# A change to a kernel

A Trainium2 kernel in raw Bass. Each change is traced through the code before it is run; then its result is given, and at the end why.

## The inputs

From the reference program:

~~~python
D_MODEL = 2048
BATCH = 1
SEQ = 256
DEPTH = 1
CTX_LEN = 256
GRID_W = 64
N_DIR = 2
D_MIX = D_MODEL
SSD_WIDTH = D_MIX // 2
GDN_WIDTH = D_MIX - SSD_WIDTH
SSD_HEAD_DIM = 64
SSD_HEADS = SSD_WIDTH // SSD_HEAD_DIM
SSD_GROUPS = 2
SSD_HEADS_PER_GROUP = SSD_HEADS // SSD_GROUPS
SSD_STATE = 128
SSD_CONV_DIM = SSD_WIDTH + 2 * SSD_GROUPS * SSD_STATE
GDN_HEAD_DIM = 128
GDN_HEADS = GDN_WIDTH // GDN_HEAD_DIM
GDN_CONV_DIM = 3 * GDN_WIDTH
CONV_K = 5
CHUNK = 128
EPS = 1e-6
OFF_XBC = D_MIX
OFF_DT = OFF_XBC + SSD_CONV_DIM
OFF_QKV = OFF_DT + N_DIR * SSD_HEADS
OFF_BETA = OFF_QKV + GDN_CONV_DIM
OFF_ALPHA = OFF_BETA + N_DIR * GDN_HEADS
IN_DIM = OFF_ALPHA + N_DIR * GDN_HEADS
DEPTH_2 = 2
ATTN_WIDTH = D_MODEL // 2
CONV_WIDTH = D_MODEL - ATTN_WIDTH
N_HEADS = 8
HEAD_DV = ATTN_WIDTH // N_HEADS
HEAD_DK = HEAD_DV // 2
N_CONV_GROUPS = 8
CONV_K_2 = 3
D_FF = 4 * D_MODEL
NUM_BUCKETS = 32
MAX_DISTANCE = 128
MAX_EXACT = NUM_BUCKETS // 2
Q_BLOCK = 128
NEG = -1e30
def setup_inputs(seed=0):
    out = dict(first_inputs(seed))
    for name, value in second_inputs(seed + 1).items():
        if name != "x":
            out[name + "_2"] = value
    return out
def setup_inputs(seed=0):
    import zlib
    import numpy as np
    out = dict(_drawn_inputs(seed))
    spreads = {}
    factors = {'conv_ssd_b': 4.064,
     'ssd_d': 2.739,
     'gdn_norm_w': 3.864,
     'q_norm_g_2': 7.083,
     'k_norm_g_2': 5.802,
     'lambda_q1_2': 2.673,
     'subln_g_2': 4.763}
    for name, (base, spread) in spreads.items():
        noise = np.random.default_rng([zlib.crc32(name.encode()), seed]).standard_normal(out[name].shape)
        drawn = base * np.exp(spread * noise) if base else spread * noise
        out[name] = jnp.asarray(drawn.astype(out[name].dtype))
    for name, factor in factors.items():
        out[name] = (out[name] * factor).astype(out[name].dtype)
    return out
~~~

## The kernel

This version passes the check below. Parts that the changes do not touch are left out, as marked.

~~~python
import math
import numpy as np
import concourse.bass as bass
from concourse import mybir
from contextlib import ExitStack
F32 = mybir.dt.float32
F32R = mybir.dt.float32r
ACT = mybir.ActivationFunctionType
ALU = mybir.AluOpType
AX = mybir.AxisListType
ds = bass.ds
P = 128
D = 2048
KT = D // P
L = 256
T = 512
C = T // P
ROW = 64
HG = 8
# ... lines 20 to 25 stand in the diff
DK = 64
BUCKETS = 32
# ... lines 28 to 35 stand in the diff
U_WOUT = U_SSD + 2 * TS
# ... lines 37 to 46 stand in the diff
N_CONST = KEEP + (6 + 2 * LEVELS) * P
DIST = 384
# ... lines 49 to 69 left out
    def put(name, k, a):
        at = CONST[name] + k * P
        out[:, at:at + P] = a
# ... lines 73 to 90 left out
def bucket_rows():
# ... lines 92 to 96 left out
    large = exact + (ratio * np.float32(BUCKETS - exact)).astype(np.int32)
# ... lines 98 to 103 stand in the diff
        self.n = c + i * (4 * groups)
        self.raw = c % RAW
        self.turn = c // RAW + i * groups
        self.slot = c % SPL
        self.bank = c % 2
    def ahead(self, k):
        return Unit(self.c + k, self.i, self.groups)
class Chain:
    def __init__(self, eng, sem):
        self.eng, self.sem, self.base, self.n = eng, sem, 0, 0
    def begin(self, i, per, start=0):
        self.before, self.per = self.base + self.n, per
        self.base, self.n = i * per + (self.before - start * per), 0
    def end(self, turns):
        assert self.n == self.per, f"{self.n} counted instructions in a turn, not {self.per}"
        self.base, self.n = self.before + turns * self.per, 0
    def add(self, instruction):
        instruction.then_inc(self.sem, 1)
        self.n += 1
    def wait(self):
        self.eng.wait_ge(self.sem, self.base + self.n)
    def link(self, instruction):
        self.add(instruction)
        self.wait()
def build(nc, stream, x_dram, const_dram, bucket_dram, par_dram, rel_dram, out_dram, scratch):
    ctx = ExitStack()
    with ctx:
        def sem(name):
            return ctx.enter_context(nc.semaphore(name))
        arena = ctx.enter_context(nc.sbuf_tensor("arena", [P, 53200], F32))
        top = {"at": 0}
        def put(name, cols, dt=F32, at=None):
            if at is None:
                at = top["at"]
                top["at"] = at + 4 * cols
            assert at + 4 * cols <= 4 * 53200, (name, at + 4 * cols - 4 * 53200)
            assert at % 32 == 0, (name, at)
            return nc.alloc_sbuf_tensor_at(name, [P, cols], dt, offset=ARENA0 + at)
        ARENA0 = nc.sbuf_base - 4 * 53200
        raw = [put(f"raw{r}", D) for r in range(RAW)]
        w_hi = [put(f"w_hi{s}", D, F32R) for s in range(SPL)]
        w_lo = [put(f"w_lo{s}", D, F32R) for s in range(SPL)]
        a_hi = put("a_hi", KT * T, F32R)
        a_lo = put("a_lo", KT * T, F32R)
        X_RES = top["at"]
# ... lines 149 to 151 left out
        by_dist = put("by_dist", DIST, at=4 * (RAW * D + 2 * SPL * D + 2 * KT * T + 16 + DIST))
        keep = put("keep", KEEP)
# ... lines 154 to 159 stand in the diff
        wk_s = put("wk_s", TS * 80)
        scans = top["at"]
        xr = put("xr", KT * T)
# ... lines 163 to 175 stand in the diff
        top["at"] = scans
        g_pad = [put(f"g_pad{j}", w) for j, w in enumerate((272, 528, 528))]
        g_acc = [put(f"g_acc{j}", w, at=X_RES + 4 * a) for j, (w, a) in enumerate(((264, 0), (520, 264), (520, 784)))]
# ... lines 179 to 204 left out
        s_C = put("s_C", 8 * P)
# ... lines 206 to 211 stand in the diff
        h_lo = put("h_lo", KT * L, F32R)
        mo = put("mo", KT * L, at=shared + 4 * KT * L)
        bias = put("bias", 2 * HEADS * L, at=4 * (RAW * D + 2 * SPL * D + KT * L))
# ... lines 215 to 232 left out
        psum = [ctx.enter_context(nc.psum_tensor(f"bank{k}", [P, 512], F32)) for k in range(8)]
        def K(name, k=0, w=P):
            at = CONST[name] + k * P
            return keep[:, at:at + w] if at < KEEP else masks[:, at - KEEP:at - KEEP + w]
        def par(name, k=0, w=1):
            at = PAR[name][0]
            return pars[:, ds(at + k, w)] if not isinstance(k, int) else pars[:, at + k:at + k + w]
        IDENT, ONES = K("ident"), K("ones")
# ... lines 241 to 247 stand in the diff
            vn_mm vn_ready s_mm s_ready o_mm osq_ready oss o_rs head_done bc_pad bc_conv bc_ready b_turned
# ... lines 249 to 254 left out
        S = {n: sem(n) for n in names}
        def split_act(act, u):
            act.wait_ge(raw_ready[u.raw], (u.turn + 1) * 16)
            if u.c >= SPL:
                act.wait_ge(unit_done, u.n - SPL + 1)
            act.copy(w_hi[u.slot][:], raw[u.raw][:]).then_inc(hi_ready, 1)
# ... lines 261 to 277 stand in the diff
            acc = psum[u.bank][:, 0:n]
            first, final = (order[0], order[-1]) if order else (0, KT - 1)
            for k in order or range(*part):
                if comes and k in comes[1]:
                    pe.wait_ge(comes[0], comes[1][k])
                wh, wl = (w[u.slot][:, k * P:(k + 1) * P] for w in (w_hi, w_lo))
                pe.matmul(acc, wh, lo[:, k, 0:n], start=(k == first), stop=False)
                pe.matmul(acc, wl, hi[:, k, 0:n], start=False, stop=False)
                last = pe.matmul(acc, wh, hi[:, k, 0:n], start=False, stop=(k == final))
            if part[1] == KT:
                last.then_inc(unit_done, 1)
        u_hi3, u_lo3 = (a[:].rearrange("p (k t) -> p k t", t=T) for a in (a_hi, a_lo))
        y_hi3, y_lo3 = (a[:, 0:KT * L].rearrange("p (k t) -> p k t", t=L) for a in (a_hi, a_lo))
        h_hi3, h_lo3 = (a[:].rearrange("p (k t) -> p k t", t=L) for a in (h_hi, h_lo))
        def leave(eng, k):
            eng.drain().then_inc(S["left"], 1)
            eng.wait_ge(S["left"], 4 * k)
        def d3(ap, n):
            return ap.rearrange("p (a b) -> p a b", b=n)
# ... lines 297 to 302 left out
        def bc(ap2, n):
            return ap2.unsqueeze(2).broadcast_to([P, ap2.shape[1], n])
# ... lines 305 to 307 left out
        def tiles(eng, g, per, body, own=None):
            if g == 0:
                with eng.Fori(0, 2) as i:
                    if own:
                        own.begin(i, per)
                    for t in range(2):
                        body(i, t, True)
                if own:
                    own.end(2)
            else:
                for t in range(4, TS):
                    body(0, t, t + 1 < TS)
# ... lines 320 to 330 left out
        def _(sp):
# ... lines 332 to 349 stand in the diff
                sp.dma_start(out_dram[q * 512:(q + 1) * 512, :].rearrange("(k p) t -> p k t", p=P),
                             d3(x_res[:, q * 4 * L:(q + 1) * 4 * L], L)).then_inc(S["out_done"], 16)
            sp.wait_ge(S["out_done"], 64)
            sp.wait_ge(S["rel_out"], 32)
        @block.gpsimd
        def _(pool):
            own = Chain(pool, S["pool_own"])
# ... lines 357 to 383 stand in the diff
            with pool.Fori(0, HG) as i:
                pool.wait_ge(S["s_ready"], i * 6 + 1)
                pool.tensor_copy(g_w[:], wk_g[:, ds(i * 48, 48)]).then_inc(S["gw_ready"], 1)
                pool.wait_ge(S["l_ready"], i + 1)
                for level in range(LEVELS):
# ... lines 389 to 392 left out
                    for d in range(2):
                        m = pool.tensor_tensor(d3(g_M[level % 2][:, d * 512:d * 512 + 512], P),
# ... lines 395 to 408 stand in the diff
            for e in range(1 + 2 * LAYERS):
# ... lines 410 to 414 left out
                src, ready, at = (mo, S["mo_ready"], 0) if e == 0 else (x_res, S["sx_upd"], (e - 1) * KT)
# ... lines 416 to 435 left out
        def _(pe):
# ... lines 437 to 447 left out
            pe.wait_ge(S["ld_par"], 32)
# ... lines 449 to 486 stand in the diff
                        unit_mm(pe, Unit(U_GDN + 4 + j, i), u_hi3, u_lo3, T if j in (1, 2) else L, part=(k0, k1))
# ... lines 488 to 531 left out
                for step in range(4):
# ... lines 533 to 549 left out
                    for d in range(2):
# ... lines 551 to 554 left out
                        if step < 3:
                            mm(psum[2 + d][:, 0:P], g_ke[:, b * P:(b + 1) * P], v, start=True, stop=True).then_inc(S["s_mm"], 1)
                        if step >= 2:
                            a = d * 2 + c
                            m = mm(psum[4][:, c * P:(c + 1) * P], v, g_A[:, a * P:(a + 1) * P],
                                   start=False, stop=(step == 3), skip_group_check=True)
                m.then_inc(S["o_mm"], 1)
# ... lines 562 to 573 stand in the diff
            unit_mm(pe, Unit(U_SSD + 1), u_hi3, u_lo3, L)
# ... lines 575 to 581 left out
            for g in range(2):
                def tile(i, t, more):
# ... lines 584 to 598 left out
# ... lines 599 to 604 stand in the diff
                        for c in range(2):
                            o = psum[7][e * 64:e * 64 + 64, c * P:(c + 1) * P]
                            for d in range(2):
# ... lines 608 to 611 left out
                                m = mm(o, s_H[:, s:s + 64], s_C[:, b * P:(b + 1) * P], start=False, stop=(d == 1),
                                       skip_group_check=True)
                    m.then_inc(S["y_mm"], 1)
                tiles(pe, g, 0, tile)
                pe.wait_ge(S["grp_sq"], g + 1)
# ... lines 617 to 623 stand in the diff
            pe.wait_ge(S["turned_ready"], 16)
            for k in range(8):
                if k >= 6:
                    pe.wait_ge(S["flip_read"], k - 5)
                mm(psum[2 + k % 6][:], K("flip"), turned[:, k * 512:(k + 1) * 512], start=True, stop=True).then_inc(S["flip_mm"], 1)
# ... lines 629 to 707 left out
        def _(act):
            own = Chain(act, S["act_own"])
            f = act.activation
            def root(out, in_, tmp, scale, last, bias=None):
                own.link(f(tmp, in_, ACT.Ln, bias=EPS_C, scale=scale))
# ... lines 713 to 761 stand in the diff
                bank = psum[v.bank]
                m = act.copy(rows4(g_pad[j][:, 2:PADW]), d3(bank[:, 0:L], ROW))
                if j:
                    m = act.copy(g_pad[j][:, PADW:PADW + L], bank[:, L:T])
                m.then_inc(S["pad_ready"], 1)
                split_act(act, v.ahead(2))
# ... lines 768 to 774 left out
            def head(i, more):
# ... lines 776 to 819 left out
                f(g_X[:, 0:L], psum[4][:, 0:L], ACT.Square).then_inc(S["osq_ready"], 1)
# ... lines 821 to 828 stand in the diff
            act.preload_act_table_set(LOG_EXP)
            with act.Fori(0, HG - 1) as i:
                own.begin(i, 3)
# ... lines 832 to 838 stand in the diff
                act.wait_ge(unit_done, u.n + 1)
# ... lines 840 to 873 left out
            for g in range(2):
                def tile(i, t, more):
# ... lines 876 to 878 left out
                    f(s_C[:, T:2 * T], psum[4][:], ACT.Exp).then_inc(S["s_exp"], 1)
# ... lines 880 to 883 left out
# ... lines 884 to 890 stand in the diff
            act.dma_start(d3(x_res[:], L), x_dram[:, 0:L].rearrange("(k p) t -> p k t", p=P)).then_inc(S["x_loaded"], 16)
            def projected4(i):
                for j in range(4):
                    u = Unit(U_WOUT + j, i)
                    act.wait_ge(unit_done, u.n + 1)
# ... lines 896 to 921 left out
            for l in range(LAYERS):
# ... lines 923 to 987 left out
                for kind, q in MLP_ORDER:
                    def turn_(i, j):
                        u = Unit(c + j, i)
                        if kind == "up":
                            at = (l * FQ + q) * KT + j + 1
                            act.wait_ge(unit_done, u.n + 1)
                            f(hbuf[:, (j % 2) * L:(j % 2) * L + L], psum[u.bank][:, 0:L], ACT.Relu).then_inc(S["relu_ready"], 1)
                            split_act(act, u.ahead(2))
# ... lines 996 to 1004 stand in the diff
            own = Chain(dve, S["dve_own"])
            tt, ts, stt = dve.tensor_tensor, dve.tensor_scalar, dve.scalar_tensor_tensor
            def conv(pad, acc, n, weight):
                own.link(ts(acc[:, 0:n], pad[:, 0:n], weight(0), None, ALU.mult))
                for k in range(1, TAPS):
                    m = stt(acc[:, 0:n], pad[:, k:k + n], weight(k), acc[:, 0:n], ALU.mult, ALU.add)
# ... lines 1011 to 1042 stand in the diff
            dve.wait_ge(S["sm_soft"], 1)
# ... lines 1044 to 1049 stand in the diff
                b = d3(psum[3][:, d * 192:d * 192 + 192], 48)
                dve.tensor_copy(cum3[:, :, d * 16:d * 16 + 16], b[:, :, d * 16:d * 16 + 16])
# ... lines 1052 to 1057 stand in the diff
                return wk_g[:].rearrange("p (h k d c) -> p h k d c", k=6, d=2, c=C)[:, :, kind]
# ... lines 1059 to 1064 left out
            for d in range(2):
# ... lines 1066 to 1068 left out
                tt(head_cols(3)[:, :, d], by_head(tm3[:, :, 64:80])[:, :, d], by_head(exp3[:, :, 32:48])[:, :, d], ALU.mult)
# ... lines 1070 to 1090 stand in the diff
                for d in range(2):
# ... lines 1092 to 1150 left out
                dve.wait_ge(S["o_rs"], i + 1)
# ... lines 1152 to 1166 stand in the diff
                dve.wait_ge(S["bc_pad"], j + 1)
                if j:
                    dve.wait_ge(S["bc_ready"], j)
                conv(s_pad, s_acc, 520 if j < 2 else 262,
                     lambda k: par("conv_ssd", (8 + j) * TAPS + k)).then_inc(S["bc_conv"], 1)
            def conv_tile(i, t):
# ... lines 1173 to 1178 stand in the diff
            for g in range(2):
                def tile(i, t, more):
# ... lines 1181 to 1191 left out
# ... lines 1192 to 1197 stand in the diff
                    for d in range(2):
                        own.add(dve.tensor_copy(s_H[:, d * 3 * P:(d * 3 + 1) * P], psum[5 + d][:, 0:P]))
                    for n in (1, 2):
                        own.wait()
# ... lines 1202 to 1221 left out
                    dve.wait_ge(S["y_mm"], i * 2 + (t + 1))
# ... lines 1223 to 1234 stand in the diff
                tt(a_lo[:, x], x_res[:, x], a_hi[:, x], ALU.subtract).then_inc(S["y_ready"], 1)
            lam = d3(par("lam", 0, LAYERS * 4 * DK), DK)
            own.link(tt(d3(b_s[:, 0:4 * DK], DK), lam[:, 0:8:2], lam[:, 1:8:2], ALU.mult))
            dve.tensor_reduce(small[:, 16:20], d3(b_s[:, 0:4 * DK], DK), AX.X, ALU.add).then_inc(S["lam_d"], 1)
# ... lines 1239 to 1265 left out
                def low(g):
                    dve.wait_ge(S["h_hi_ready"], e * 8 + g + 1)
                    tt(h_lo[:, g * T:(g + 1) * T], hbuf[:, (g % 2) * T:(g % 2) * T + T], h_hi[:, g * T:(g + 1) * T],
                       ALU.subtract).then_inc(S["h_ready2"], 1)
# ... lines 1270 to 1279 left out
            for l in range(LAYERS):
# ... lines 1281 to 1345 left out
                def add_to_x(i, c, j, signal):
                    u = Unit(c + j, i)
                    dve.wait_ge(unit_done, u.n + 1)
                    x = x_res[:, ds(i * (4 * L) + j * L, L)]
# ... lines 1350 to 1356 stand in the diff
# ... lines 1357 to 1360 left out
                for kind, q in MLP_ORDER:
                    def turn_(i, j):
                        if kind == "up":
# ... lines 1364 to 1367 left out
                            tt(a_lo[:, tile], hbuf[:, (2 + j % 2) * L:(3 + j % 2) * L], a_hi[:, tile], ALU.subtract
# ... lines 1369 to 1375 stand in the diff
def run(eng, turn, last):
    with eng.Fori(0, 3 if last else 4) as i:
        for j in range(4):
            turn(i, j)
    if last:
        for j in range(4):
            turn(3, j)
# ... lines 1383 to 1385 left out
def kernel(**inputs):
# ... lines 1387 to 1397 left out
    z, x, bc = columns(w_in[:, 0:2048]), columns(w_in[:, xbc:xbc + 1024]), columns(w_in[:, xbc + 1024:dt])
# ... lines 1399 to 1413 left out
    stream = np.concatenate(parts)
# ... lines 1415 to 1418 left out
    def par(name, v):
        at, w = PAR[name]
        assert v.shape == (P, w), (name, v.shape)
        pars[:, at:at + w] = v
# ... lines 1423 to 1456 left out
    scratch = [nc.dram_tensor("by_distance", (2 * HEADS, DIST), F32, kind="Internal").ap(),
               nc.dram_tensor("bias_table", (P, 2 * HEADS * L), F32, kind="Internal").ap()]
# ... lines 1459 to 1461 left out
~~~

## The check

Each version is built for the chip and then run in the instruction-level simulator with its race detector on. The run must end, and the outputs must be finite and agree with the reference within bounds. A version can fail by a data race, a semaphore race, a deadlock, NaN or inf, wrong values, a read of memory that it has not written, or a refusal by the build. The simulator fills memory that was never written with NaN and refuses most reads of bytes that still belong to an earlier tile.

## Change 1, to the kernel above

~~~diff
--- before.py
+++ after.py
@@ -20,6 +20,7 @@
 TS = 8
 TAPS = 5
 EPS = 1e-6
+SMALL_AT = 7776
 BIG = 1e30
 LEVELS = 7
 HEADS = 8
@@ -28,8 +29,9 @@
 LAYERS = 2
 LOG_EXP = "natural_log_exp_and_others"
 FQ = 4
+N_GATE = 16
 U_ADA = 0
-U_SMALL = 48
+U_SMALL = 48 - N_GATE
 U_GDN = U_SMALL + 1
 U_BC = U_GDN + 4 * HG
 U_SSD = U_BC + 4
@@ -37,10 +39,12 @@
 U_LAYER = U_WOUT + KT
 N_IN2 = 6 * HEADS
 N_LAYER = N_IN2 + KT + 2 * FQ * KT
-N_UNITS = U_LAYER + LAYERS * N_LAYER
+N_SEQ = U_LAYER + LAYERS * N_LAYER
+N_UNITS = N_SEQ + N_GATE
 RAW = 4
 SPL = 2
-EARLY = 8
+PAIRS = 4
+GATE_ROW = 32
 CONST = {"ident": 0, "ones": P, "flip": 2 * P, "blk": 3 * P, "sel": 4 * P}
 KEEP = 4 * P + 8
 CONST.update({"tri": KEEP, "pos": KEEP + 2 * P, "neg": KEEP + 4 * P, "level": KEEP + 6 * P})
@@ -98,6 +102,12 @@
     bucket = np.where(n < exact, n, np.minimum(large, BUCKETS - 1))
     bucket = np.where(dist < 0, BUCKETS, bucket)
     return (np.arange(BUCKETS + 1)[:, None] == bucket[None, :]).astype(np.float32)
+def ada_group(g):
+    return g // 2 + (4 if g % 2 == 0 else 0)
+def stream_row(n):
+    if not isinstance(n, int):
+        return n + N_GATE
+    return ada_group(n // 4) * 4 + n % 4 if n < U_SMALL else n + N_GATE
 class Unit:
     def __init__(self, c, i=0, groups=1):
         self.c, self.i, self.groups = c, i, groups
@@ -154,6 +164,7 @@
         pars = put("pars", (N_PAR + 7) // 8 * 8)
         mods = put("mods", 96)
         cols = put("cols", 8)
+        cs = put("cs", 2 * KT)
         shared = top["at"]
         masks = put("masks", N_CONST - KEEP)
         wk_g = put("wk_g", HG * 48)
@@ -163,13 +174,12 @@
         xsq = put("xsq", 2 * T)
         rs1 = put("rs1", T)
         ln1 = put("ln1", T)
-        mrow = put("mrow", 512)
-        cs = put("cs", 2 * KT)
+        mrow = [put(f"mrow{k}", 512, at=X_RES + 4 * 2048 * k) for k in range(2)]
         c4 = put("c4", 4 * KT, F32R)
         coef = put("coef", 2 * KT)
-        top["at"] = scans
-        sm = put("sm", T)
-        sm_e = put("sm_e", T)
+        sm = put("sm", T, at=X_RES + 4 * 3072)
+        sm_e = put("sm_e", T, at=X_RES + 4 * 3584)
+        top["at"] = scans + 4 * SMALL_AT
         tm = put("tm", C * P)
         gcum, gtot, gend, gexp, gdec = (put(n, C * 48) for n in ("gcum", "gtot", "gend", "gexp", "gdec"))
         gmul = put("gmul", 8)
@@ -206,6 +216,8 @@
         s_H = put("s_H", 6 * P)
         s_y = put("s_y", L)
         s_r = put("s_r", L)
+        gate_raw = [put("gate_raw0", 1024, at=shared + 4 * 6 * P), put("gate_raw1", 1024)]
+        gate_acc = put("gate_acc", 512, at=shared + 4 * (6 * P + 1024))
         top["at"] = shared
         h_hi = put("h_hi", KT * L, F32R)
         turned = put("turned", KT * L, at=shared)
@@ -241,7 +253,8 @@
         EPS_C, QS_C, ONE_C, ZERO_C = (cols[:, k:k + 1] for k in range(4))
         raw_ready = [sem(f"raw_ready{r}") for r in range(RAW)]
         hi_ready, lo_ready, unit_done = sem("hi_ready"), sem("lo_ready"), sem("unit_done")
-        names = """ld_par ld_x ld_masks ld_rel half_hi cols_set c_silu c_ready sq1 x_sq x_sq_used ss1 rs1_ready xr_ready
+        names = """ld_par ld_x ld_masks ld_rel cols_set c_silu c_ready sq0 sq0_used x_sq x_sq_used ss1 rs1_ready coef_set shift_set
+            gate_in gate_used gate_acc_ready gate_mm
             mrow_ready ada_cols u_f32 u_hi u_ready sm_lin sm_soft sm_mul sm_beta sm_turned tm_ready sm_sums
             sm_cum sm_exp left pads_set pad_ready conv_done gw_ready g_rows g_ss sq_ready gr_ready kn_ready gram
             dpre dexp tok_used l_ready aq_ready m_ready x_mm xp_ready first_ut uu_mm ut_ready nw_mm nw_ready
@@ -261,17 +274,6 @@
         def split_dve(dve, u):
             dve.wait_ge(hi_ready, u.n + 1)
             dve.tensor_tensor(w_lo[u.slot][:], raw[u.raw][:], w_hi[u.slot][:], ALU.subtract).then_inc(lo_ready, 1)
-        def split_act_halves(act, u):
-            act.wait_ge(raw_ready[u.raw], (u.turn + 1) * 16)
-            if u.c >= SPL:
-                act.wait_ge(unit_done, u.n - SPL + 1)
-            act.copy(w_hi[u.slot][:, 0:D // 2], raw[u.raw][:, 0:D // 2]).then_inc(S["half_hi"], 1)
-            act.copy(w_hi[u.slot][:, D // 2:D], raw[u.raw][:, D // 2:D]).then_inc(hi_ready, 1)
-        def split_dve_halves(dve, u):
-            for half, ready in ((slice(0, D // 2), S["half_hi"]), (slice(D // 2, D), hi_ready)):
-                dve.wait_ge(ready, u.n + 1)
-                m = dve.tensor_tensor(w_lo[u.slot][:, half], raw[u.raw][:, half], w_hi[u.slot][:, half], ALU.subtract)
-            m.then_inc(lo_ready, 1)
         def unit_mm(pe, u, hi, lo, n, comes=None, order=None, part=(0, KT)):
             if part[0] == 0:
                 pe.wait_ge(lo_ready, u.n + 1)
@@ -332,18 +334,18 @@
             def load(n, r, wait):
                 if wait is not None:
                     sp.wait_ge(lo_ready, wait)
-                sp.dma_start(raw[r][:], stream[ds(n, 1) if not isinstance(n, int) else slice(n, n + 1)]
+                at = stream_row(n)
+                sp.dma_start(raw[r][:], stream[ds(at, 1) if not isinstance(at, int) else slice(at, at + 1)]
                              .rearrange("a p m -> p (a m)")).then_inc(raw_ready[r], 16)
-            for n in range(RAW):
-                load(n, n, None)
-            for r in range(RAW):
-                load(RAW + r, r, r + 1)
+            for r in range(4):
                 sp.dma_start(d3(xr[:, r * 4 * T:(r + 1) * 4 * T], T),
                              x_dram[r * 512:(r + 1) * 512, :].rearrange("(k p) t -> p k t", p=P)).then_inc(S["ld_x"], 16)
-            with sp.Fori(2, N_UNITS // RAW) as i:
+            for n in range(U_SMALL + RAW):
+                load(n, n % RAW, n - RAW + 1 if n >= RAW else None)
+            with sp.Fori(U_SMALL // RAW + 1, N_SEQ // RAW) as i:
                 for r in range(RAW):
                     load(i * RAW + r, r, i * RAW + (r - RAW + 1))
-            for n in range(N_UNITS // RAW * RAW, N_UNITS):
+            for n in range(N_SEQ // RAW * RAW, N_SEQ):
                 load(n, n % RAW, n - RAW + 1)
             for q in range(4):
                 sp.wait_ge(S["x_final"], 4 * (q + 1))
@@ -357,27 +359,14 @@
             pool.dma_start(relb[0:BUCKETS, :], rel_dram).then_inc(S["ld_rel"], 16)
             pool.dma_start(onehot[0:BUCKETS + 1, :], bucket_dram).then_inc(S["ld_rel"], 16)
             pool.memset(relb[BUCKETS:BUCKETS + 1, :], -BIG).then_inc(S["rel_set"], 1)
-            pool.dma_start(masks[:], const_dram[:, KEEP:N_CONST]).then_inc(S["ld_masks"], 16)
             pool.wait_ge(S["rel_set"], 1)
             pool.memset(EPS_C, EPS)
             pool.memset(QS_C, -0.5 * math.log(HG * 16))
             pool.memset(ONE_C, 1.0)
             pool.memset(ZERO_C, 0.0).then_inc(S["cols_set"], 1)
-            own.add(pool.memset(xsq[:, T:2 * T], 0.0))
-            pool.wait_ge(S["ld_x"], 64)
-            with pool.Fori(0, KT) as i:
-                own.begin(i, 2)
-                x = xr[:, ds(i * T, T)]
-                own.link(pool.tensor_tensor(xsq[:, 0:T], x, x, ALU.mult))
-                own.link(pool.tensor_tensor(xsq[:, T:2 * T], xsq[:, T:2 * T], xsq[:, 0:T], ALU.add))
-            own.end(KT)
-            pool.tensor_copy(xsq[:, 0:T], xsq[:, T:2 * T]).then_inc(S["sq1"], 1)
-            pool.wait_ge(S["rs1_ready"], 1)
-            with pool.Fori(0, KT) as i:
-                x = xr[:, ds(i * T, T)]
-                pool.tensor_tensor(x, x, rs1[:], ALU.mult).then_inc(S["xr_ready"], 1)
-            leave(pool, 1)
-            leave(pool, 2)
+            pool.wait_ge(S["ss1"], 1)
+            pool.dma_start(masks[:], const_dram[:, KEEP:N_CONST]).then_inc(S["ld_masks"], 16)
+            pool.wait_ge(S["u_ready"], KT)
             for j in range(3):
                 last = pool.memset(g_pad[j][:], 0.0)
             last.then_inc(S["pads_set"], 1)
@@ -395,14 +384,23 @@
                                                d3(g_L[:, d * 512:d * 512 + 512], P),
                                                over(K("level", d * LEVELS + level), 4), ALU.mult)
                     m.then_inc(S["m_ready"], 1)
-            leave(pool, 3)
+            leave(pool, 1)
             pool.memset(s_pad[:], 0.0).then_inc(S["pads_set"], 1)
+            def gate_load(i, t, h):
+                row = i * 4 + (GATE_ROW + t * 2 + h // 2)
+                src = stream[ds(row, 1) if not isinstance(row, int) else slice(row, row + 1), :,
+                             (h % 2) * 1024:(h % 2 + 1) * 1024]
+                pool.dma_start(gate_raw[h % 2][:], src.rearrange("a p m -> p (a m)")).then_inc(S["gate_in"], 16)
             for g in range(2):
                 def columns_of(i, t, more):
                     pool.wait_ge(S["h_ready"], i * 2 + (t + 1))
                     pool.tensor_copy(s_w[:], wk_s[:, ds(i * 160 + t * 80, 80)]).then_inc(S["sw_ready"], 1)
+                    for h in range(4):
+                        if not (isinstance(i, int) and t < 4) and not (t == 0 and h < 2):
+                            pool.wait_ge(S["gate_used"], i * 8 + (t * 4 + h - 1))
+                        gate_load(i, t, h)
                 tiles(pool, g, 0, columns_of)
-            leave(pool, 4)
+            leave(pool, 2)
             pool.wait_ge(S["rel_out"], 16)
             pool.dma_start(d3(turned[:], L), bass.AP(scratch[0].tensor, 0, [[1, P], [DIST, 2 * HEADS], [1, L]])
                            ).then_inc(S["turned_ready"], 16)
@@ -449,38 +447,46 @@
             pe.wait_ge(S["ld_rel"], 32)
             pe.wait_ge(S["rel_set"], 1)
             mm(psum[5][0:16, 0:DIST], relb[0:BUCKETS + 1, :], onehot[0:BUCKETS + 1, :], start=True, stop=True).then_inc(S["rel_mm"], 1)
+            for k in range(KT):
+                pe.wait_ge(S["sq0"], k + 1)
+                m = mm(psum[4][:], ONES, xsq[:, (k % 2) * T:(k % 2 + 1) * T], start=(k == 0), stop=(k == KT - 1))
+                m.then_inc(S["sq0_used" if k < KT - 1 else "ss1"], 1)
             pe.wait_ge(S["c_ready"], 1)
-            def modulation(i):
+            def to_columns(g):
+                pe.wait_ge(S["mrow_ready"], g + 1)
+                for j in range(4):
+                    at = ada_group(g) * 8 + j * 2
+                    m = mm(psum[3][:, at:at + 2], mrow[g % 2][0:4, j * P:(j + 1) * P], K("sel", 0, 2)[0:4, :],
+                           start=True, stop=True)
+                m.then_inc(S["ada_cols"], 1)
+            for g in range(2 * PAIRS):
                 for q in range(4):
-                    u = Unit(q, i)
+                    u = Unit(4 * g + q)
                     for w, ready in ((w_hi, hi_ready), (w_lo, lo_ready)):
                         pe.wait_ge(ready, u.n + 1)
                         for k in range(4):
-                            m = mm(psum[2][0:4, :], c4[:, (q * 4 + k) * 4:(q * 4 + k) * 4 + 4], w[u.slot][:, k * 512:(k + 1) * 512],
+                            m = mm(psum[6 + g % 2][0:4, :], c4[:, (q * 4 + k) * 4:(q * 4 + k) * 4 + 4],
+                                   w[u.slot][:, k * 512:(k + 1) * 512],
                                    start=(q + k == 0 and w is w_hi), stop=(q * 4 + k == 15 and w is w_lo))
                     m.then_inc(unit_done, 1)
-                pe.wait_ge(S["mrow_ready"], i + 1)
-                for j in range(4):
-                    m = mm(psum[3][:, ds(i * 8 + j * 2, 2)], mrow[0:4, j * P:(j + 1) * P], K("sel", 0, 2)[0:4, :],
-                           start=True, stop=True)
-                m.then_inc(S["ada_cols"], 1)
-            with pe.Fori(0, EARLY) as i:
-                modulation(i)
-            pe.wait_ge(S["sq1"], 1)
-            mm(psum[4][:], ONES, xsq[:, 0:T], start=True, stop=True).then_inc(S["ss1"], 1)
-            with pe.Fori(EARLY, 12) as i:
-                modulation(i)
+                    if q == 2 and g:
+                        to_columns(g - 1)
+            to_columns(2 * PAIRS - 1)
+            def first_unit(j):
+                unit_mm(pe, Unit(U_GDN + j), u_hi3, u_lo3, T if j in (1, 2) else L)
             unit_mm(pe, Unit(U_SMALL), u_hi3, u_lo3, T, comes=(S["u_ready"], {k: k + 1 for k in range(KT)}))
-            leave(pe, 1)
+            first_unit(0)
             pe.wait_ge(S["sm_beta"], 1)
             turn(2, [sm_e[:, c * P:(c + 1) * P] for c in range(C)]).then_inc(S["sm_turned"], 1)
+            first_unit(1)
             pe.wait_ge(S["tm_ready"], 1)
             pe.wait_ge(S["ld_masks"], 16)
             log = d3(tm[:], P)[:, :, 0:48]
             for d in range(2):
                 mm(d3(psum[3][:, d * 192:d * 192 + 192], 48), K("tri", d), log, start=True, stop=True)
             mm(d3(psum[4][:, 0:192], 48), ONES, log, start=True, stop=True).then_inc(S["sm_sums"], 1)
-            leave(pe, 2)
+            first_unit(2)
+            first_unit(3)
             def head(i, more):
                 def ahead(j, k0, k1):
                     if more:
@@ -562,12 +568,10 @@
                 pe.wait_ge(S["osq_ready"], i + 1)
                 mm(psum[5][:, 0:L], ONES, g_X[:, 0:L], start=True, stop=True).then_inc(S["oss"], 1)
                 ahead(3, 14, KT)
-            for j in range(4):
-                unit_mm(pe, Unit(U_GDN + j), u_hi3, u_lo3, T if j in (1, 2) else L)
             with pe.Fori(0, HG - 1) as i:
                 head(i, True)
             head(HG - 1, False)
-            leave(pe, 3)
+            leave(pe, 1)
             for j in range(4):
                 unit_mm(pe, Unit(U_BC + j), u_hi3, u_lo3, T if j < 2 else L)
             unit_mm(pe, Unit(U_SSD), u_hi3, u_lo3, T)
@@ -599,6 +603,13 @@
                     m.then_inc(S["st_mm"], 1)
                     if more:
                         unit_mm(pe, nxt.ahead(1), u_hi3, u_lo3, L)
+                    if t % 2:
+                        pe.wait_ge(S["gate_acc_ready"], i + (t // 2 + 1))
+                        for j in range(4):
+                            at = L + 4 * (t // 2) + j
+                            m = mm(psum[7][:, ds(i * 4 + at, 1)] if not isinstance(i, int) else psum[7][:, at:at + 1],
+                                   gate_acc[:, j * P:(j + 1) * P], ONES[:, 0:1], start=True, stop=True, skip_group_check=True)
+                        m.then_inc(S["gate_mm"], 1)
                     pe.wait_ge(S["s_mc_ready"], i * 2 + (t + 1))
                     pe.wait_ge(S["h_ready"], i * 2 + (t + 2))
                     for e in range(2):
@@ -617,7 +628,7 @@
                 for k in range(4):
                     m = mm(psum[7][:, 0:L], ONES, s_M[:, k * L:(k + 1) * L], start=(k == 0), stop=(k == 3))
                 m.then_inc(S["grp_ss"], 1)
-            leave(pe, 4)
+            leave(pe, 2)
             quarters = (S["y_ready"], {4 * q: q + 1 for q in range(4)})
             for j in range(4):
                 unit_mm(pe, Unit(U_WOUT + j), y_hi3, y_lo3, L, None if j else quarters)
@@ -713,49 +724,6 @@
                 f(out, tmp, ACT.Exp, bias=ZERO_C if bias is None else bias, scale=-0.5).then_inc(S[last], 1)
             act.dma_start(keep[:], const_dram[:, 0:KEEP]).then_inc(S["ld_par"], 16)
             act.dma_start(pars[:, 0:N_PAR], par_dram).then_inc(S["ld_par"], 16)
-            act.wait_ge(S["ld_par"], 32)
-            act.wait_ge(S["cols_set"], 1)
-            own.link(f(cs[:], par("c", 0, 2 * KT), ACT.Silu))
-            act.copy(d3(c4[:], 4)[:, :, 0:2], d3(cs[:], 2)).then_inc(S["c_silu"], 1)
-            split_act_halves(act, Unit(0))
-            split_act_halves(act, Unit(1))
-            act.preload_act_table_set(LOG_EXP)
-            act.wait_ge(S["rel_copy"], 1)
-            act.dma_start(scratch[0], by_dist[0:16, :]).then_inc(S["rel_out"], 16)
-            def modulation(i):
-                for q in range(4):
-                    u = Unit(q, i)
-                    act.wait_ge(unit_done, u.n + 1)
-                    if q == 3:
-                        act.copy(mrow[0:4, :], psum[2][0:4, :]).then_inc(S["mrow_ready"], 1)
-                    split_act_halves(act, u.ahead(2))
-            with act.Fori(0, EARLY) as i:
-                modulation(i)
-            act.wait_ge(S["ss1"], 1)
-            root(rs1[:], psum[4][:], ln1[:], 1.0 / D, "rs1_ready")
-            with act.Fori(EARLY, 12) as i:
-                modulation(i)
-            for k in range(KT):
-                act.wait_ge(S["u_f32"], k + 1)
-                act.copy(a_hi[:, k * T:(k + 1) * T], xr[:, k * T:(k + 1) * T]).then_inc(S["u_hi"], 1)
-            leave(act, 1)
-            act.wait_ge(S["sm_lin"], 1)
-            own.link(f(sm_e[:], sm[:], ACT.Abs))
-            own.link(f(sm_e[:], sm_e[:], ACT.Exp, scale=-1.0))
-            f(gmul[:, 0:1], par("a_log"), ACT.Exp)
-            f(sm_e[:], sm_e[:], ACT.Ln, bias=ONE_C).then_inc(S["sm_soft"], 1)
-            split_act(act, Unit(U_SMALL + 2))
-            act.wait_ge(S["sm_mul"], 1)
-            f(sm_e[64:96, :], sm[64:96, :], ACT.Exp, scale=-1.0).then_inc(S["sm_beta"], 1)
-            act.wait_ge(S["sm_turned"], 1)
-            act.copy(tm[:], psum[2][:]).then_inc(S["tm_ready"], 1)
-            act.wait_ge(S["sm_cum"], 1)
-            f(gexp[:], gcum[:], ACT.Exp)
-            f(gdec[:], gtot[:], ACT.Exp)
-            f(gend[:], gend[:], ACT.Exp).then_inc(S["sm_exp"], 1)
-            leave(act, 2)
-            act.wait_ge(S["pads_set"], 1)
-            act.wait_ge(S["rel_out"], 16)
             def padded(u, j):
                 v = u.ahead(j)
                 act.wait_ge(unit_done, v.n + 1)
@@ -821,8 +789,61 @@
                 act.preload_act_table_set(LOG_EXP)
                 act.wait_ge(S["oss"], i + 1)
                 root(g_M[0][:, L:2 * L], psum[5][:, 0:L], g_M[0][:, 0:L], 1.0 / P, "o_rs")
-            for j in range(3):
-                padded(Unit(U_GDN), j)
+            act.wait_ge(S["cols_set"], 1)
+            for k in range(KT):
+                if k % 4 == 0:
+                    act.wait_ge(S["ld_x"], (k // 4 + 1) * 16)
+                if k >= 2:
+                    act.wait_ge(S["sq0_used"], k - 1)
+                f(xsq[:, (k % 2) * T:(k % 2 + 1) * T], xr[:, k * T:(k + 1) * T], ACT.Square).then_inc(S["sq0"], 1)
+            act.wait_ge(S["ld_par"], 32)
+            own.link(f(cs[:], par("c", 0, 2 * KT), ACT.Silu))
+            act.copy(d3(c4[:], 4)[:, :, 0:2], d3(cs[:], 2)).then_inc(S["c_silu"], 1)
+            split_act(act, Unit(0))
+            split_act(act, Unit(1))
+            act.preload_act_table_set(LOG_EXP)
+            act.wait_ge(S["ss1"], 1)
+            root(rs1[:], psum[4][:], ln1[:], 1.0 / D, "rs1_ready")
+            act.wait_ge(S["rel_copy"], 1)
+            act.dma_start(scratch[0], by_dist[0:16, :]).then_inc(S["rel_out"], 16)
+            def modulation_row(g):
+                act.wait_ge(unit_done, 4 * g + 4)
+                act.copy(mrow[g % 2][0:4, :], psum[6 + g % 2][0:4, :]).then_inc(S["mrow_ready"], 1)
+            def high(k):
+                act.wait_ge(S["u_f32"], k + 1)
+                act.wait_ge(S["shift_set"], k // 4 + 1)
+                for v in range(2):
+                    x = slice(k * T + v * L, k * T + (v + 1) * L)
+                    m = f(a_hi[:, x], xr[:, x], ACT.Identity, bias=mods[:, 2 * k + v:2 * k + v + 1])
+                m.then_inc(S["u_hi"], 1)
+            for n in range(2, U_SMALL + 2):
+                split_act(act, Unit(n))
+                if n % 4 == 1 and n > 4:
+                    modulation_row(n // 4 - 1)
+                k = (n - 12) // 8 * 4 + n % 4
+                if n >= 12 and n % 8 >= 4:
+                    high(k)
+            for k in range(KT - 4, KT):
+                high(k)
+            act.wait_ge(S["sm_lin"], 1)
+            split_act(act, Unit(U_SMALL + 2))
+            own.link(f(sm_e[:], sm[:], ACT.Abs))
+            own.link(f(sm_e[:], sm_e[:], ACT.Exp, scale=-1.0))
+            f(gmul[:, 0:1], par("a_log"), ACT.Exp)
+            f(sm_e[:], sm_e[:], ACT.Ln, bias=ONE_C).then_inc(S["sm_soft"], 1)
+            act.wait_ge(S["sm_mul"], 1)
+            f(sm_e[64:96, :], sm[64:96, :], ACT.Exp, scale=-1.0).then_inc(S["sm_beta"], 1)
+            act.wait_ge(S["pads_set"], 1)
+            act.wait_ge(S["rel_out"], 16)
+            padded(Unit(U_GDN), 0)
+            act.wait_ge(S["sm_turned"], 1)
+            act.copy(tm[:], psum[2][:]).then_inc(S["tm_ready"], 1)
+            padded(Unit(U_GDN), 1)
+            act.wait_ge(S["sm_cum"], 1)
+            f(gexp[:], gcum[:], ACT.Exp)
+            f(gdec[:], gtot[:], ACT.Exp)
+            f(gend[:], gend[:], ACT.Exp).then_inc(S["sm_exp"], 1)
+            padded(Unit(U_GDN), 2)
             for j in range(3):
                 m = silu(0, 0, j)
             own.link(m)
@@ -832,7 +853,7 @@
                 head(i, True)
             own.end(HG - 1)
             head(HG - 1, False)
-            leave(act, 3)
+            leave(act, 1)
             act.wait_ge(S["pads_set"], 2)
             for j in range(4):
                 u = Unit(U_BC + j)
@@ -884,7 +905,7 @@
                 f(s_M[:], x_res[:, g * 4 * L:(g + 1) * 4 * L], ACT.Square).then_inc(S["grp_sq"], 1)
                 act.wait_ge(S["grp_ss"], g + 1)
                 root(s_y[:], psum[7][:, 0:L], s_r[:], 1.0 / 512, "grp_rs")
-            leave(act, 4)
+            leave(act, 2)
             for q in range(4):
                 act.copy(a_hi[:, q * 1024:(q + 1) * 1024], x_res[:, q * 1024:(q + 1) * 1024]).then_inc(S["y_hi"], 1)
             act.wait_ge(S["y_ready"], 4)
@@ -996,9 +1017,9 @@
                             act.wait_ge(S["sq_relu"], i * 4 + at)
                             tile = i * (4 * L) + ((q % 2) * KT + j) * L
                             act.copy(a_hi[:, ds(tile, L)], hbuf[:, (2 + j % 2) * L:(3 + j % 2) * L]).then_inc(S["hi_relu"], 1)
-                        elif not isinstance(i, int) or u.c + i * 4 + 2 < N_UNITS:
+                        elif not isinstance(i, int) or u.c + i * 4 + 2 < N_SEQ:
                             split_act(act, u.ahead(2))
-                    run(act, turn_, c + KT == N_UNITS)
+                    run(act, turn_, c + KT == N_SEQ)
                     c += KT
         @block.vector
         def _(dve):
@@ -1011,32 +1032,57 @@
                     if k < TAPS - 1:
                         own.link(m)
                 return m
+            def conv_head(i, h, j):
+                dve.wait_ge(S["pad_ready"], i * 3 + (h * 3 + j + 1))
+                conv(g_pad[j], g_acc[j], 520 if j else 262,
+                     lambda k: par("conv_gdn", i * TAPS + ((j * HG + h) * TAPS + k))).then_inc(S["conv_done"], 1)
             dve.wait_ge(S["c_silu"], 1)
             tt(d3(c4[:], 4)[:, :, 2:4], d3(cs[:], 2), d3(c4[:], 4)[:, :, 0:2], ALU.subtract).then_inc(S["c_ready"], 1)
             dve.wait_ge(S["rel_mm"], 1)
             dve.tensor_copy(by_dist[0:16, :], psum[5][0:16, 0:DIST]).then_inc(S["rel_copy"], 1)
-            split_dve_halves(dve, Unit(0))
-            split_dve_halves(dve, Unit(1))
-            with dve.Fori(0, 12) as i:
-                for q in range(4):
-                    split_dve_halves(dve, Unit(q + 2, i))
-            dve.wait_ge(S["ada_cols"], 12)
-            dve.wait_ge(S["xr_ready"], KT)
-            own.link(tt(d3(mods[:], 2), d3(psum[3][:, 0:96], 2), bc(par("b_ada", 0, 48), 2), ALU.add))
-            own.link(stt(d3(coef[:], 2), d3(mods[:, 32:64], 2), 1.0, bc(par("pre", 0, KT), 2), ALU.add, ALU.mult))
+            split_dve(dve, Unit(0))
+            split_dve(dve, Unit(1))
+            def coefs(p):
+                dve.wait_ge(S["ada_cols"], 2 * p + 1)
+                x = slice(32 + 8 * p, 40 + 8 * p)
+                own.link(tt(d3(mods[:, x], 2), d3(psum[3][:, x], 2), bc(par("b_ada", 16 + 4 * p, 4), 2), ALU.add))
+                own.link(stt(d3(coef[:, 8 * p:8 * p + 8], 2), d3(mods[:, x], 2), 1.0, bc(par("pre", 4 * p, 4), 2),
+                             ALU.add, ALU.mult))
+            def shifts(p):
+                dve.wait_ge(S["ada_cols"], 2 * p + 2)
+                x = slice(8 * p, 8 * p + 8)
+                own.add(tt(d3(mods[:, x], 2), d3(psum[3][:, x], 2), bc(par("b_ada", 4 * p, 4), 2), ALU.add
+                           ))
+                own.wait()
+                dve.sem_inc(S["shift_set"], 1)
+            def scaled(k):
+                for v in range(2):
+                    x = xr[:, k * T + v * L:k * T + (v + 1) * L]
+                    m = stt(x, x, coef[:, 2 * k + v:2 * k + v + 1], rs1[:, v * L:(v + 1) * L], ALU.mult, ALU.mult)
+                m.then_inc(S["u_f32"], 1)
             def low(k):
                 dve.wait_ge(S["u_hi"], k + 1)
-                tt(a_lo[:, k * T:(k + 1) * T], xr[:, k * T:(k + 1) * T], a_hi[:, k * T:(k + 1) * T],
-                   ALU.subtract).then_inc(S["u_ready"], 1)
-            for k in range(KT):
                 for v in range(2):
-                    x = xr[:, k * T + v * L:k * T + (v + 1) * L]
-                    m = ts(x, x, coef[:, 2 * k + v:2 * k + v + 1], mods[:, 2 * k + v:2 * k + v + 1], ALU.mult, ALU.add)
-                m.then_inc(S["u_f32"], 1)
-                if k:
-                    low(k - 1)
-            low(KT - 1)
-            leave(dve, 1)
+                    x = slice(k * T + v * L, k * T + (v + 1) * L)
+                    m = stt(a_lo[:, x], xr[:, x], mods[:, 2 * k + v:2 * k + v + 1], a_hi[:, x], ALU.add, ALU.subtract)
+                m.then_inc(S["u_ready"], 1)
+            for n in range(2, U_SMALL + 2):
+                split_dve(dve, Unit(n))
+                if n == 7:
+                    dve.wait_ge(S["rs1_ready"], 1)
+                if n % 8 == 7:
+                    coefs(n // 8)
+                if n % 8 == 3 and n > 8:
+                    shifts(n // 8 - 1)
+                if n >= 8 and n % 8 < 4 and n < U_SMALL:
+                    scaled((n // 8 - 1) * 4 + n % 8)
+                if n >= 13 and (n - 13) % 8 < 4 and n < U_SMALL:
+                    low((n - 13) // 8 * 4 + (n - 13) % 8)
+            for k in range(KT - 4, KT):
+                scaled(k)
+            shifts(PAIRS - 1)
+            for k in range(KT - 4, KT):
+                low(k)
             dve.wait_ge(unit_done, U_SMALL + 1)
             ts(sm[:], psum[0][:], par("sign"), par("dt_bias"), ALU.mult, ALU.add).then_inc(S["sm_lin"], 1)
             split_dve(dve, Unit(U_SMALL + 2))
@@ -1044,6 +1090,9 @@
             own.add(stt(sm[:], sm[:], 0.0, sm_e[:], ALU.max, ALU.add))
             own.link(tt(gmul[:, 1:2], gmul[:, 0:1], par("mul"), ALU.mult))
             ts(sm_e[:], sm[:], gmul[:, 1:2], None, ALU.mult).then_inc(S["sm_mul"], 1)
+            dve.wait_ge(S["ld_masks"], 16)
+            split_dve(dve, Unit(U_GDN + 2))
+            conv_head(0, 0, 0)
             dve.wait_ge(S["sm_sums"], 1)
             cum3, tot3, end3, exp3, dec3 = (d3(a[:], 48) for a in (gcum, gtot, gend, gexp, gdec))
             for d in range(2):
@@ -1052,6 +1101,8 @@
                 own.add(dve.tensor_copy(cum3[:, :, 32 + d * 8:40 + d * 8], b[:, :, 32 + d * 8:40 + d * 8]))
             own.link(dve.tensor_copy(gtot[:], psum[4][:, 0:192]))
             tt(gend[:], gtot[:], gcum[:], ALU.subtract).then_inc(S["sm_cum"], 1)
+            split_dve(dve, Unit(U_GDN + 3))
+            conv_head(0, 0, 1)
             dve.wait_ge(S["sm_exp"], 1)
             tm3 = d3(tm[:], P)
             def head_cols(kind, k=0):
@@ -1070,21 +1121,15 @@
                 for kind, a in ((0, tm3[:, :, 0:32]), (1, cum3[:, :, 0:32]), (2, tm3[:, :, 96:128]), (4, dec3[:, :, 0:32])):
                     dve.tensor_copy(tile_cols(kind, d), by_tile(a, d))
                 tt(tile_cols(3, d), by_tile(tm3[:, :, 96:128], d), by_tile(end3[:, :, 0:32], d), ALU.mult)
-            leave(dve, 2)
             dve.memset(g_S[:, 0:P], 0.0).then_inc(S["head_done"], 1)
             dve.memset(g_S[:, P:2 * P], 0.0).then_inc(S["tile_done"], 1)
             dve.memset(g_vn[:, 0:P], 0.0).then_inc(S["s_ready"], 1)
             dve.memset(g_vn[:, P:2 * P], 0.0).then_inc(S["h_ready"], 1)
-            dve.wait_ge(S["ld_masks"], 16)
             def col(kind, d, c):
                 k = kind * 8 + d * 4 + c
                 return g_w[:, k:k + 1]
             def cols4(kind, d):
                 return g_w[:, kind * 8 + d * 4:kind * 8 + d * 4 + 4]
-            def conv_head(i, h, j):
-                dve.wait_ge(S["pad_ready"], i * 3 + (h * 3 + j + 1))
-                conv(g_pad[j], g_acc[j], 520 if j else 262,
-                     lambda k: par("conv_gdn", i * TAPS + ((j * HG + h) * TAPS + k))).then_inc(S["conv_done"], 1)
             def head(i, more):
                 u = Unit(U_GDN, i)
                 dve.wait_ge(S["g_rows"], i + 1)
@@ -1152,15 +1197,14 @@
                 own.link(stt(g_vn[:], psum[4][:, 0:L], par("gdn_norm"), g_M[0][:, L:2 * L], ALU.mult, ALU.mult))
                 z = x_res[:, ds(i * L + HG * L, L)]
                 tt(z, z, g_vn[:], ALU.mult).then_inc(S["head_done"], 1)
-            for j in range(3):
-                split_dve(dve, Unit(U_GDN + j + 2))
-                conv_head(0, 0, j)
+            split_dve(dve, Unit(U_GDN + 4))
+            conv_head(0, 0, 2)
             with dve.Fori(0, HG - 1) as i:
                 own.begin(i, 13)
                 head(i, True)
             own.end(HG - 1)
             head(HG - 1, False)
-            leave(dve, 3)
+            leave(dve, 1)
             dve.wait_ge(S["pads_set"], 2)
             for j in range(4):
                 split_dve(dve, Unit(U_BC + j + 2))
@@ -1173,6 +1217,23 @@
                 dve.wait_ge(S["sx_pad"], i * 2 + (t + 1))
                 conv(s_pad, s_acc, 520, lambda k: par("conv_ssd", i * (2 * TAPS) + (t * TAPS + k))).then_inc(S["sx_conv"], 1)
                 split_dve(dve, Unit(U_SSD + 2 * t + 2, i))
+            def gate_sums(i, t):
+                for h in range(4):
+                    dve.wait_ge(S["gate_in"], i * 128 + 16 * (4 * t + h + 1))
+                    for k in range(2):
+                        kt = (t % 2) * 8 + h * 2 + k
+                        w, c = gate_raw[h % 2][:, k * 512:(k + 1) * 512], cs[:, 2 * kt:2 * kt + 1]
+                        if kt == 0:
+                            m = ts(gate_acc[:], w, c, None, ALU.mult)
+                        else:
+                            m = stt(gate_acc[:], w, c, gate_acc[:], ALU.mult, ALU.add)
+                        own.add(m)
+                        if k == 0 or h < 3:
+                            own.wait()
+                    dve.sem_inc(S["gate_used"], 1)
+                if t % 2:
+                    own.wait()
+                    dve.sem_inc(S["gate_acc_ready"], 1)
             dve.wait_ge(S["bc_ready"], 4)
             conv_tile(0, 0)
             dve.wait_ge(S["bc_tok"], 1)
@@ -1192,6 +1253,7 @@
                     for d in range(2):
                         m = tt(d3(s_de[:, d * T:(d + 1) * T], 64), d3(psum[2][:], 64), bc(s_w[:, 48 + d * 8:56 + d * 8], 64), ALU.mult)
                     m.then_inc(S["s_de_ready"], 1)
+                    gate_sums(i, t)
                     for d in range(2):
                         tt(d3(s_dt[:, d * L:(d + 1) * L], 64), d3(psum[2][:, 0:L], 64), bc(s_w[:, 32 + d * 8:36 + d * 8], 64), ALU.mult)
                     dve.wait_ge(S["st_mm"], i * 2 + (t + 1))
@@ -1223,12 +1285,14 @@
                     own.link(stt(s_y[:], s_x[t % 2][:, 0:L], par("skip", i * 2 + t), psum[7][:, 0:L], ALU.mult, ALU.add))
                     z = x_res[:, ds(i * (2 * L) + t * L, L)]
                     tt(z, z, s_y[:], ALU.mult).then_inc(S["tile_done"], 1)
-                tiles(dve, g, 2 * 11, tile, own)
+                tiles(dve, g, 2 * 19, tile, own)
                 dve.wait_ge(S["grp_rs"], g + 1)
                 for k in range(4):
                     x = x_res[:, (g * 4 + k) * L:(g * 4 + k + 1) * L]
                     stt(x, x, par("ssd_norm", g * 4 + k), s_y[:], ALU.mult, ALU.mult)
-            leave(dve, 4)
+            dve.wait_ge(S["gate_mm"], 4)
+            tt(mods[:, 64:96:2], psum[7][:, L:L + KT], par("b_ada", 32, KT), ALU.add)
+            leave(dve, 2)
             for q in range(4):
                 dve.wait_ge(S["y_hi"], q + 1)
                 x = slice(q * 1024, (q + 1) * 1024)
@@ -1350,7 +1414,7 @@
                     m = tt(x, x, psum[u.bank][:, 0:L], ALU.add)
                     if signal:
                         m.then_inc(S[signal], 1)
-                    if not isinstance(i, int) or u.c + i * 4 + 2 < N_UNITS:
+                    if not isinstance(i, int) or u.c + i * 4 + 2 < N_SEQ:
                         split_dve(dve, u.ahead(2))
                 with dve.Fori(0, KT // 4) as i:
                     for j in range(4):
@@ -1369,7 +1433,7 @@
                                ).then_inc(S["mlp_ready"], 1)
                         else:
                             add_to_x(i, c, j, None if q < 3 else "sx_upd" if l + 1 < LAYERS else "x_final")
-                    run(dve, turn_, c + KT == N_UNITS)
+                    run(dve, turn_, c + KT == N_SEQ)
                     c += KT
 def lam_init(l):
     return 0.8 - 0.6 * math.exp(-0.3 * l)
~~~

### Trace

1. Hunks in order.
- Constants: `U_SMALL` becomes 32, so `U_GDN` 33, `U_BC` 65, `U_SSD` 69, `U_WOUT` 85, `U_LAYER` 101, `N_SEQ` 485, `N_UNITS` 501. `ada_group` and `stream_row` are new.
- Buffers: `cs` moves; `mrow` becomes two buffers over `X_RES`; `sm` and `sm_e` move over `X_RES`; `gate_raw` and `gate_acc` appear, mostly over `masks`.
- Semaphores: `sq0`, `sq0_used`, `coef_set`, `shift_set`, `gate_*` arrive; `half_hi`, `sq1`, `xr_ready` go.
- SP: x loads first, then the stream through `stream_row`.
- Pool: the square sums go; gate loads on `gate_in`, `gate_used`; `leave` renumbered.
- PE: ones-matmuls into bank 4, modulation in banks 6, 7 and 3, `first_unit`, gate matmuls in bank 7 from column 256.
- ACT: squares, unrolled modulation, `high`, interleaved `padded`.
- DVE: `coefs`, `shifts`, `scaled`, `low`, `gate_sums`, final gate add to `mods`.

2. Do the stream rows cover the units? `ada_group` gives 4,0,5,1,6,2,7,3 for groups 0 to 7, rows 0 to 31. Units 32 to 484 take rows 48 to 500. Gate rows are 32 to 47: `i * 4 + (GATE_ROW + t * 2 + h // 2)` is 32 at i=0,t=0,h=0, 39 at i=1,t=1,h=3, and 47 at t=7,h=3. The static SP loop ends at 35, the Fori runs 36 to 483, and the tail is 484. The shift of 16 preserves slot, raw and bank parity. Closed.

3. Modulation order. `coefs(p)` runs at n=8p+7 and waits for `ada_cols` 2p+1. `to_columns(2p)` follows unit 8p+6, already split, and needs `modulation_row(2p)` at ACT n=8p+5. For p=0: unit 6, ACT n=5, DVE n=7. No cycle.
Can PE write bank 3 while DVE reads it? The next `to_columns(2p+1)` follows unit 8p+10, whose `lo_ready` comes after the linked reads in `coefs(p)`. `shifts(p)` at n=8p+11 likewise precedes unit 8p+14. In the last pair, `to_columns(7)` needs no later unit than 31, and `coefs(3)` at n=31 is linked after `split_dve(Unit(31))`; but PE needs `mrow_ready` 8 from ACT, and `modulation_row(7)` runs at n=33 after `split_act(Unit(33))`, which needs only `unit_done` 32. `to_columns(6)` precedes unit 31 on PE, so `coefs(3)` is released before `to_columns(7)` but is not acknowledged to it. That is a narrow possible DVE-read and PE-write overlap in bank 3, needing DVE to be several copies late.

4. `mrow` addresses. `X_RES` is `top["at"]` after `a_lo`: `RAW * D` is 8192 columns, the `w` buffers 8192, `a_hi` and `a_lo` 16384, so column 32768. `mrow[0]` is at `X_RES + 0`, columns 32768 to 33279, and the copy writes partitions 0 to 3.
`by_dist` is at `4 * (RAW * D + 2 * SPL * D + 2 * KT * T + 16 + DIST)`, that is, 32768+400. It spans 33168 to 33551. The overlap is 112 columns, 33168 to 33279, on partitions 0 to 3.

5. Is the last read of `by_dist` finished before that write? ACT runs
`act.wait_ge(S["rel_copy"], 1)`
`act.dma_start(scratch[0], by_dist[0:16, :]).then_inc(S["rel_out"], 16)`
then goes straight to the loop. At n=5, after `split_act(act, Unit(5))`, the test `n % 4 == 1 and n > 4` calls `modulation_row(0)`:
`act.wait_ge(unit_done, 4 * g + 4)`
`act.copy(mrow[g % 2][0:4, :], psum[6 + g % 2][0:4, :])`.
`unit_done` 4 comes from PE, which waits for splits, `c_ready` and the squares; none depends on `rel_out`. The waits on `rel_out` are ACT's, just before `padded(Unit(U_GDN), 0)` and again in its layer loop, Pool's after `leave(pool, 2)`, and SP's at the end. All come after the write. The old kernel kept `mrow` in its own space among the scans, so its late wait sufficed.
Issuing the DMA from the same engine does not finish it: the Trainium skill's page on DMA says that the ordering available is the full completion semaphore. So the DMA's read of `by_dist` and ACT's write of `mrow[0]` are unordered. The same rewrite recurs for groups 2, 4 and 6. This is a data race, although in time the DMA may well have ended.

6. Partial waits on `ld_x`. SP issues four x DMAs back to back, each adding 16 to one semaphore, and ACT waits `(k // 4 + 1) * 16`: 16 at k=0, 32 at k=4. The old code waited only for 64. The skill's DMA page warns that two DMAs in flight on one semaphore let such a wait pass before the earlier one has landed. ACT's `Square` at k=0 may therefore read `xr` columns still being written. Whether this would be named as a semaphore race or as a data race on `xr` depends on how the detector treats one queue, which nothing printed decides. `gate_in` has the same form with two loads in flight.

7. Gate buffers. `gate_raw0` takes masks columns 768 to 1791 and `gate_acc` 1792 to 2303; `level` begins at `KEEP + 6 * P`, so only level masks are overwritten, after `leave(pool, 1)`. At i=1,t=0 no `gate_used` wait is made for h<2. Does load 8 overtake sum 6? `pool.wait_ge(S["h_ready"], i * 2 + (t + 1))` asks for 3, posted in the DVE's state step after tile 1's `gate_sums` and an `own.wait()`. Closed by that wait.
At t=0,h=3 the `sem_inc` can precede the last multiply-add. Load 5 also needs `h_ready` 2, after the `own.wait()` following the state copies, which counts that instruction. Closed.

8. Chain counts: `gate_sums` adds 4*2=8 per tile, 11 to 19, matching `2 * 19`. `gate_acc` is rewritten at t=2 only after DVE waited for `y_mm` of tile 1, and PE's matmuls complete in order, so its gate read is over. In bank 7 the gate matmuls precede the tile's y matmuls, and clearing bits leaves data intact; the opening y lines are omitted.

9. Other moves: `sm` and `sm_e` cover `X_RES` columns 3072 to 4095, clear of the three `g_acc` buffers ending at 1304. `leave` has two calls on each of four engines, matching waits 4 and 8. `xsq` reuse is held by `sq0_used` k-1.

10. Weighing: the `mrow[0]` write over `by_dist` has no ordering on any schedule, and its overlap follows from printed addresses. The `ld_x` partial wait comes earlier and could be reported as a semaphore race, or as the data race on `xr` that it permits. The bank 3 case is likewise unordered, though its overlap in time is only possible. The forecast is a data race, with a semaphore race as the second choice.

Verdict before the run: it fails with a data race (chance of passing: 13 in 100).

### Result

The version failed with a semaphore race.

~~~text
SemaphoreRace: Activation (I-10404) waits for semaphore $108 ld_x >= 16, which can be met by SP (I-154) (incremented it to 16) and also by SP (I-157) (incremented it to 64): on hardware the wait may pass after either.
~~~

## Trying a fix

Step 6 found this fault. Its partial wait is `ld_x >= 16`, made by Activation I-10404; SP I-154 and I-157 are x loads on semaphore $108, the last one reaching 64. Each quarter needs its own semaphore. Mended too: `gate_in` (step 6), `mrow[0]` over `by_dist` (step 5) and bank 3 (step 3).

~~~diff
--- before.py
+++ after.py
@@ -254,6 +254,6 @@
         raw_ready = [sem(f"raw_ready{r}") for r in range(RAW)]
         hi_ready, lo_ready, unit_done = sem("hi_ready"), sem("lo_ready"), sem("unit_done")
-        names = """ld_par ld_x ld_masks ld_rel cols_set c_silu c_ready sq0 sq0_used x_sq x_sq_used ss1 rs1_ready coef_set shift_set
-            gate_in gate_used gate_acc_ready gate_mm
+        names = """ld_par ld_x0 ld_x1 ld_x2 ld_x3 ld_masks ld_rel cols_set c_silu c_ready sq0 sq0_used x_sq x_sq_used ss1 rs1_ready coef_set shift_set
+            gate_in0 gate_in1 gate_used gate_acc_ready gate_mm
             mrow_ready ada_cols u_f32 u_hi u_ready sm_lin sm_soft sm_mul sm_beta sm_turned tm_ready sm_sums
             sm_cum sm_exp left pads_set pad_ready conv_done gw_ready g_rows g_ss sq_ready gr_ready kn_ready gram
@@ -340,5 +340,5 @@
             for r in range(4):
                 sp.dma_start(d3(xr[:, r * 4 * T:(r + 1) * 4 * T], T),
-                             x_dram[r * 512:(r + 1) * 512, :].rearrange("(k p) t -> p k t", p=P)).then_inc(S["ld_x"], 16)
+                             x_dram[r * 512:(r + 1) * 512, :].rearrange("(k p) t -> p k t", p=P)).then_inc(S[f"ld_x{r}"], 16)
             for n in range(U_SMALL + RAW):
                 load(n, n % RAW, n - RAW + 1 if n >= RAW else None)
@@ -391,5 +391,5 @@
                 src = stream[ds(row, 1) if not isinstance(row, int) else slice(row, row + 1), :,
                              (h % 2) * 1024:(h % 2 + 1) * 1024]
-                pool.dma_start(gate_raw[h % 2][:], src.rearrange("a p m -> p (a m)")).then_inc(S["gate_in"], 16)
+                pool.dma_start(gate_raw[h % 2][:], src.rearrange("a p m -> p (a m)")).then_inc(S[f"gate_in{h % 2}"], 16)
             for g in range(2):
                 def columns_of(i, t, more):
@@ -455,4 +455,6 @@
             def to_columns(g):
                 pe.wait_ge(S["mrow_ready"], g + 1)
+                if g % 2:
+                    pe.wait_ge(S["coef_set"], g // 2 + 1)
                 for j in range(4):
                     at = ada_group(g) * 8 + j * 2
@@ -793,5 +795,5 @@
             for k in range(KT):
                 if k % 4 == 0:
-                    act.wait_ge(S["ld_x"], (k // 4 + 1) * 16)
+                    act.wait_ge(S[f"ld_x{k // 4}"], 16)
                 if k >= 2:
                     act.wait_ge(S["sq0_used"], k - 1)
@@ -809,4 +811,6 @@
             def modulation_row(g):
                 act.wait_ge(unit_done, 4 * g + 4)
+                if g == 0:
+                    act.wait_ge(S["rel_out"], 16)
                 act.copy(mrow[g % 2][0:4, :], psum[6 + g % 2][0:4, :]).then_inc(S["mrow_ready"], 1)
             def high(k):
@@ -1049,4 +1053,5 @@
                 own.link(stt(d3(coef[:, 8 * p:8 * p + 8], 2), d3(mods[:, x], 2), 1.0, bc(par("pre", 4 * p, 4), 2),
                              ALU.add, ALU.mult))
+                dve.sem_inc(S["coef_set"], 1)
             def shifts(p):
                 dve.wait_ge(S["ada_cols"], 2 * p + 2)
@@ -1220,5 +1225,5 @@
             def gate_sums(i, t):
                 for h in range(4):
-                    dve.wait_ge(S["gate_in"], i * 128 + 16 * (4 * t + h + 1))
+                    dve.wait_ge(S[f"gate_in{h % 2}"], i * 64 + 16 * (2 * t + h // 2 + 1))
                     for k in range(2):
                         kt = (t % 2) * 8 + h * 2 + k
~~~

Each x wait now counts one DMA. Two gate loads can be in flight, one per parity, and the next of a parity follows the sum that waited; counts are 64 per turn. `rel_out` frees `by_dist`, and `coef_set` orders `coefs(p)` before `to_columns(2p+1)` without a cycle. The cost is four more semaphores. The main risk is a hidden fault in the moved buffers or the bank 7 sums, resting partly on left-out lines. A pass is somewhat likelier than not. Chance of passing: 62 in 100.

The patched version read memory that it had not written, or went out of bounds.

~~~text
RuntimeError: Attempt to read data for sbuf tensor a_lo_58 (id: 16) accessed memory that's uninitialized
~~~

### A second try, on top of the first

The semaphore race is gone, and a fault that it hid now shows. The message says that `a_lo` was read before it was written. In the DVE loop the test `(n - 13) % 8 < 4` admits n = 13 to 16 for k = 0 to 3, 21 to 24 for 4 to 7, and 29 to 32 for 8 to 11, but `n < U_SMALL`, with `U_SMALL` 32, cuts off n = 32. The tail starts at `KT - 4`, which is 12, so `low(11)` is never called. PE waits for `u_ready` 12 at k = 11; `low(12)` supplies that count, and PE then reads columns 5632 to 6143 of `a_lo`, which nothing has filled. The change's bound is the fault. The repair must call `low(11)` in its turn. The calls of `scaled`, `high`, `coefs` and `shifts` were recounted and are complete.

~~~diff
--- before.py
+++ after.py
@@ -1082,5 +1082,5 @@
                 if n >= 8 and n % 8 < 4 and n < U_SMALL:
                     scaled((n // 8 - 1) * 4 + n % 8)
-                if n >= 13 and (n - 13) % 8 < 4 and n < U_SMALL:
+                if n >= 13 and (n - 13) % 8 < 4 and n <= U_SMALL:
                     low((n - 13) // 8 * 4 + (n - 13) % 8)
             for k in range(KT - 4, KT):
~~~

The wider bound adds only n = 32, since n = 33 gives remainder 4. `low(11)` waits for `u_hi` 12, which ACT posts at n = 31, so no cycle forms, and `u_ready` now reaches `KT` in order; without it the waits for 16 would also hang. No buffer or semaphore is added. What remains is a fault in the later stages, the gate sums above all, that neither run reached. That weighs moderately against a pass. Chance of passing: 72 in 100.

The patched version passed the check.

The pass bears out both causes: one semaphore per x load ended the race, and `low(11)` filled the unwritten part of `a_lo`. This cures both faults, though it was not run on a chip. The hunks for `gate_in`, `rel_out` and `coef_set` are not proven one by one. ACT gives up running group 0's `mrow` copy beside the `by_dist` DMA. The `coef_set` wait is needed for group 7; for groups 1, 3 and 5 `lo_ready` already gave that order.

## Why change 1 failed

The rule of the first run: a wait for a count is a semaphore race when, as the message says, it can be met by the increments that it counted and also by another, one ordered neither after the wait nor after the increments that it counted. The Trainium skill's DMA page agrees, since DMAs in flight on one semaphore fill each other's counts. The old Pool line `pool.wait_ge(S["ld_x"], 64)` needed all four loads, so it was sound.

The second run has another rule: a counting semaphore says how many tiles were produced, not which. When one tile is skipped, the next tile's increment stands in for it, and the reader takes bytes that nobody wrote. The old loop `for k in range(KT):`, with `low(k - 1)` in it and `low(KT - 1)` after it, left no tile out.

A chip can be harmed by the first fault. By that DMA page such a wait can pass early, and `Square` would read stale `xr` columns (not run).

The trace in hindsight. Step 6 found the real lines, but left the fault class open, saying that "nothing printed decides" it. Step 10 then ranked the `mrow[0]` overlap first. ACT meets the first `ld_x` wait at k=0, ahead of any `mrow` copy.

A certain fault went unvisited: the trace never counted the calls of `low` under `if n >= 13 and (n - 13) % 8 < 4 and n < U_SMALL:`. Listing its values of n against `KT` shows the gap at n=32. The second run showed it as an uninitialized read, and the total of `u_ready` would also have stopped at 15 while PE and Pool want 16.

The overlap in steps 4 and 5 holds by arithmetic, and the patched version orders it with a wait for `rel_out`. Step 3's bank 3 case is ordered there by `coef_set`. No run named either one.

Step 7 leans on where `h_ready` is posted without saying that those lines are left out.

To carry over. When a wait for the full total of several DMAs on one semaphore is changed into stepwise waits, check whether other DMAs on it can already be in flight, ordered neither after the wait nor after the increments that it counted; if so, the partial count identifies none of them, so give each in-flight load its own semaphore, issue the next load only after the wait, or keep the wait for the full total. When a loop is unrolled into conditions on an index, list the calls that they admit: a skipped one leaves its tile unwritten while a later one supplies its count.
